# A change to a kernel

A Trainium2 kernel in raw Bass. Each change is traced through the code before it is run; then its result is given, and at the end why.

## The inputs

From the reference program:

~~~python
D_MODEL = 1024
BATCH = 1
SEQ = 1024
DEPTH = 2
DEC_BATCH = 8
DEC_SEQ = 8
PAST_LEN = 4096
PAGE_SIZE = 128
F32 = jnp.float32
EPS = 1e-6
N_EVEN = (DEPTH + 1) // 2
N_ODD = DEPTH // 2
GLA_HEADS = 4
GLA_DK = 64
GLA_DV = 128
GLA_RANK = 16
GLA_TAU = 16.0
GLA_CHUNK = 64
GLA_QK = GLA_HEADS * GLA_DK
GLA_VW = GLA_HEADS * GLA_DV
MLA_HEADS = 8
MLA_NOPE = 64
MLA_ROPE = 32
MLA_V = 64
MLA_QK = MLA_NOPE + MLA_ROPE
MLA_VW = MLA_HEADS * MLA_V
Q_LORA = 384
KV_LORA = 256
ROPE_THETA = 10000.0
Q_BLOCK = 128
EVEN_SPLITS = (GLA_QK, GLA_QK, GLA_VW, GLA_VW, GLA_RANK, Q_LORA, KV_LORA, MLA_ROPE, MLA_VW)
EVEN_IN = sum(EVEN_SPLITS)
EVEN_MIX = GLA_VW + MLA_VW
D_RNN = 1280
RNN_BLOCKS = 10
RNN_BW = D_RNN // RNN_BLOCKS
CONV_W = 4
LRU_C = 8.0
kernel_name = 'hybrid_gla_mla_rglru_step'
~~~

The reference program's inputs, by name, type and shape:

~~~text
x_prompt: float32 [1, 1024, 1024]
x_sample: float32 [8, 8, 1024]
state_gla: float32 [1, 8, 4, 64, 128]
cache_ckv: float32 [1, 320, 128, 256]
cache_kr: float32 [1, 320, 128, 32]
state_rglru_h: float32 [1, 8, 1280]
state_rglru_conv: float32 [1, 8, 3, 1280]
page_table: int32 [8, 32]
ln_even: float32 [1, 1024]
w_in_even: float32 [1, 1024, 2736]
gla_w_f2: float32 [1, 16, 256]
gla_b_f: float32 [1, 256]
gla_out_norm: float32 [1, 128]
mla_q_norm: float32 [1, 384]
mla_kv_norm: float32 [1, 256]
mla_w_uq: float32 [1, 384, 768]
mla_w_ukv: float32 [1, 256, 1024]
mla_qh_norm: float32 [1, 96]
mla_kh_norm: float32 [1, 96]
w_out_even: float32 [1, 1024, 1024]
ln_odd: float32 [1, 1024]
w_in_odd: float32 [1, 1024, 2560]
conv_w: float32 [1, 4, 1280]
conv_b: float32 [1, 1280]
rg_w_a: float32 [1, 10, 128, 128]
rg_b_a: float32 [1, 1280]
rg_w_x: float32 [1, 10, 128, 128]
rg_b_x: float32 [1, 1280]
rg_lambda: float32 [1, 1280]
w_out_odd: float32 [1, 1280, 1024]
~~~

## The kernel

This version passes the check below. Parts that the changes do not touch are left out, as marked.

~~~python
from contextlib import ExitStack
import itertools
import numpy as np
import concourse.bass as bass
from concourse import mybir
F32 = mybir.dt.float32
F32R = mybir.dt.float32r
I32 = mybir.dt.int32
ALU = mybir.AluOpType
ACT = mybir.ActivationFunctionType
X = mybir.AxisListType.X
EPS = 1e-6
P = 128
DM = 1024
KC = DM // P
SEQ = 1024
NB, NT = 8, 8
NS = NB * NT
TOK = SEQ + NS
PT = SEQ // P
TILES = PT + 1
HG, DK, DV, RANK = 4, 64, 128, 16
TAU = 16.0
CH = 64
NCH = SEQ // CH
HM, NOPE, ROPE, VD = 8, 64, 32, 64
QKD = NOPE + ROPE
QL, KVL = 384, 256
QW = HG * DK
# ... lines 30 to 36 left out
PAST, PAGE = 4096, 128
# ... lines 38 to 47 left out
HALVES = (slice(0, 64), slice(64, P))
def rows(t):
    return P if t < PT else NS
def cols(t):
    return slice(t * P, t * P + rows(t))
def over(ap, axis, n):
    a = ap.unsqueeze(axis)
    shape = list(a.shape)
    shape[axis] = n
    return a.broadcast_to(shape)
class Steps:
    def __init__(self, sem):
        self.sem, self.n = sem, 0
# ... lines 61 to 64 left out
class Core:
    def __init__(self, nc, ctx):
        self.nc, self.ctx, self.kept = nc, ctx, {}
# ... lines 68 to 70 left out
        self.pool_steps = Steps(self.sem("pool_steps"))
    def inverse_root(self, pool, x):
        return pool.tensor_tensor(x, x, self.mhalf[0:x.shape[0], :].broadcast_to(list(x.shape)), ALU.pow)
    def sem(self, name):
        handle = self.nc.alloc_semaphore(name=name, num=self.spare.pop(0) if self.spare else None)
        self.own.append(handle)
        return handle
# ... lines 78 to 95 left out
    def sb(self, ctx, name, shape, dt=F32, side="left"):
        return ctx.enter_context(self.nc.sbuf_tensor(name, shape, dt, side=side))
    def ps(self, ctx, name, shape):
        return ctx.enter_context(self.nc.psum_tensor(name, shape, F32))
# ... lines 100 to 103 left out
    def table(ctx, name, shape, rows_of=False):
# ... lines 105 to 127 left out
        step = c.dve_steps
# ... lines 129 to 139 left out
def norm_transpose(c, layer, src, gain, xh, xl, load_constants=None, wait_constants=None, prepare=None):
# ... lines 141 to 143 left out
    with ExitStack() as ctx:
# ... lines 145 to 148 left out
        sq = c.sb(ctx, tag + "sq", [P, DM])
# ... lines 150 to 159 left out
        with nc.Block() as block:
# ... lines 161 to 170 left out
            def _(act):
# ... lines 172 to 176 left out
                def high(t):
                    n = first + t
                    act.wait_ge(gained, n + 1)
                    split_high(act, xh[:, :, cols(t)], whole[:, n % 2, :, 0:rows(t)]).then_inc(high_made, 1)
# ... lines 181 to 195 left out
            def _(dve):
# ... lines 197 to 203 left out
                for t in range(TILES):
# ... lines 205 to 208 left out
                    dve.tensor_tensor(whole[:, n % 2, :, 0:rows(t)], pt[(first + t) % 2][:, :, 0:rows(t)],
                                      over(gain[:, :], 2, rows(t)), ALU.mult).then_inc(gained, 1)
# ... lines 211 to 233 left out
def project_even(c, d, xh, xl, gla_in, qm, km, et):
    first_sem = len(c.own)
    nc = c.nc
    v, qk, fa = gla_in
    RAW, PARTS = 2, 10
    blocks = [(C_Q, 512), (C_V, VW), (C_GA, VW), (C_CQ, QL), (C_CK, KVROW), (C_GB, VW)]
    with ExitStack() as ctx:
# ... lines 241 to 267 left out
        before = {u: n for n, (u, _, _) in enumerate(spilled)}
# ... lines 269 to 275 left out
        with nc.Block() as block:
# ... lines 277 to 287 left out
            def _(dve):
# ... lines 289 to 301 left out
                def floor(i):
                    dve.wait_ge(made, units.index(("f", i)) + 1)
                    dve.tensor_scalar(g[:, :], flat(i), c.b_f[:, i:i + 1], 0.0, ALU.add, ALU.min).then_inc(floored, 1)
# ... lines 305 to 307 left out
                    dve.sem_inc(summed, 1)
# ... lines 309 to 311 left out
                    dve.tensor_tensor(qm[:, i, :], qk[:, i, :], qm[:, i, :], ALU.mult).then_inc(scaled, 1)
                    dve.wait_ge(exped, 4 * i + 2)
                    dve.tensor_tensor(km[:, i, :], qk[:, 2 + i, :], km[:, i, :], ALU.mult).then_inc(scaled, 1)
                    dve.wait_ge(exped, 4 * i + 3)
                    dve.wait_ge(scaled, 4 * i + 2)
                    dve.tensor_tensor(qk[:, i, :], qk[:, i, :], e[:, :], ALU.mult).then_inc(scaled, 1)
# ... lines 318 to 320 left out
                    dve.tensor_tensor(qk[:, 2 + i, :], qk[:, 2 + i, :], end[:, :], ALU.mult).then_inc(scaled, 1)
# ... lines 322 to 329 left out
            def _(pe):
                for u, (b, i) in enumerate(units):
# ... lines 332 to 352 left out
                    else:
                        n = blocks[b][1]
                        for k in range(KC):
# ... lines 356 to 358 left out
                            for part, (x, w) in enumerate(((xh, wh), (xh, wl), (xl, wh))):
                                mm = pe.matmul(z[0:rows(i), 0, 0:n], x[:, k, cols(i)], w[:, m % PARTS, 0:n],
# ... lines 361 to 364 left out
                    if b in last_of and i == last_of[b]:
                        pe.wait_ge(made, u + 1)
                        pe.sem_inc(w_used, 1)
            @block.scalar
            def _(act):
# ... lines 370 to 396 left out
                act.activation(fh[:, KC * RANK:], c.ones[:, :], ACT.Copy, scale=0.0)
# ... lines 398 to 401 left out
                for u, (b, i) in enumerate(units):
# ... lines 403 to 410 left out
                    elif b in (0, "fa"):
                        m = P if b == 0 else RANK
                        dst = qk[:, i, :] if b == 0 else fa[:, :]
                        scale = DK ** -0.5 if b == 0 and i < 2 else 1.0
                        act.activation(dst[:, 0:2 * third].rearrange("p (a n) -> p a n", a=2), z[0:m, 0:2, 0:third],
                                       ACT.Copy, scale=scale)
                        act.activation(dst[:, 2 * third:], z[0:m, 2, 0:TOK - 2 * third], ACT.Copy, scale=scale)\
                           .then_inc(kept, 1)
                    else:
# ... lines 420 to 427 left out
                        done = act.activation(dst, z[0:r, 0, 0:blocks[b][1]], ACT.Silu if b in (2, 5) else ACT.Copy)
                        done.then_inc(kept, 1)
                        if b >= 2:
                            act.wait_ge(kept, u + 1)
                            name, lo, hi = places[b]
                            act.dma_start(d[name][cols(i), lo:hi], dst).then_inc(stored[n % 2], 16)
# ... lines 434 to 441 left out
def gla(c, d, big, ga, v, qk, qm, km, et, cqk, lat):
    first_sem = len(c.own)
    nc = c.nc
    with ExitStack() as ctx:
        csq = c.sb(ctx, "csq", [P, QL])
        cm = c.sb(ctx, "gla_causal", [P, P])
        cms = c.sb(ctx, "gla_causal_s", [NS, NS])
# ... lines 449 to 456 stand in the diff
        qz = c.sb(ctx, "gla_qz", [P, 2, NB, NS])
        kz = c.sb(ctx, "gla_kz", [NS, NB, QW])
# ... lines 459 to 465 stand in the diff
        k_made, k_kept = c.sem("k_made"), c.sem("k_kept")
        u_made, s_made = c.sem("u_made"), c.sem("s_made")
        z_made, zk_made = c.sem("z_made"), c.sem("zk_made")
# ... lines 469 to 479 stand in the diff
                for dst, name in ((cm, "gla_causal"), (cms, "gla_causal_s"), (rm, "gla_rows")):
                    sp.dma_start(dst[:, :], d[name]).then_inc(masks_in, 16)
                for t in range(TILES):
# ... lines 483 to 499 stand in the diff
                    if t >= 1:
                        pe.wait_ge(a_kept, t)
                    for h in range(HG):
                        w = HALVES[h % 2]
                        mm = pe.matmul(pa[h % 2][0:rows(t), h // 2, 0:rows(t)], km[w, h // 2, cols(t)],
                                       qm[w, h // 2, cols(t)], start=True, stop=True)
                    mm.then_inc(a_made, 1)
                    if t >= 1:
                        pe.wait_ge(k_kept, t)
                    for i in range(2):
                        mm = pe.transpose(pk[0:rows(t), i * P:(i + 1) * P], qk[:, 2 + i, cols(t)],
                                          c.ident[:, :])
                    mm.then_inc(k_made, 1)
                def updates(t):
                    pe.wait_ge(k_kept, t + 1)
# ... lines 515 to 521 stand in the diff
                            mm = pe.matmul(pu[n % 2][w, h // 2, :], k_tok[s, t % 2, h * DK:(h + 1) * DK],
                                           v[s, t, h * DV:(h + 1) * DV], start=True, stop=True)
                        mm.then_inc(u_made, 1)
                def turn(t):
                    pe.wait_ge(o_done, t + 1)
                    if t >= 1:
                        pe.wait_ge(x_kept, t)
                    for h in range(HG):
                        mm = pe.transpose(px[:, h, 0:rows(t)], o[0:rows(t), t % 2, h * DV:(h + 1) * DV],
                                          c.ident[0:rows(t), 0:rows(t)])
                    mm.then_inc(x_made, 1)
                scores(0)
# ... lines 534 to 554 stand in the diff
                    if t + 1 < PT:
# ... lines 556 to 577 stand in the diff
                                       v[0:NS, PT, h * DV:(h + 1) * DV], start=True, stop=True)
                    mm.then_inc(u_made, 1)
# ... lines 580 to 590 stand in the diff
                    pool.tensor_tensor(g4, g4, over(c.out_norm[0:rows(t), :], 1, HG), ALU.mult).then_inc(ga_scaled, 1)
                gates(0)
                gates(1)
                for t in range(TILES):
                    if t + 2 < TILES:
                        gates(t + 2)
                    r = r4[0:rows(t), t, :]
                    pool.wait_ge(o_summed, t + 1)
                    c.pool_steps(pool, pool.tensor_scalar(r, r, EPS, None, ALU.add))
                    c.inverse_root(pool, r).then_inc(o_rooted, 1)
                pool.wait_ge(latents_squared, 1)
                c.pool_steps(pool, pool.tensor_scalar(lat[:, 0:PT, 0:2], lat[:, 0:PT, 0:2], EPS, None, ALU.add))
                c.pool_steps(pool, pool.tensor_scalar(lat[0:NS, PT:, 0:2], lat[0:NS, PT:, 0:2], EPS, None, ALU.add))
                for m in (lat[:, 0:PT, 0:2], lat[0:NS, PT:, 0:2]):
                    c.pool_steps(pool, pool.tensor_tensor(m, m, over(c.mhalf[0:m.shape[0], :], 1, m.shape[1])
                                                          .broadcast_to(list(m.shape)), ALU.pow))
            @block.scalar
            def _(act):
                for t in range(TILES):
                    r = rows(t)
                    act.wait_ge(tile_in[t // 3], 96)
                    for i, (a, b) in enumerate(((0, QL), (QL, QL + KVL), (QL + KVL, QL + KVROW))):
                        n = (QL, KVL, QKD)[i]
                        c.act_steps(act, act.activation(csq[0:r, 0:b - a], cqk[0:r, t, a:b], ACT.Square,
# ... lines 615 to 625 stand in the diff
                        act.activation(big[:, 0:4, cols(t - 1)], px[:, :, 0:P], ACT.Copy).then_inc(x_kept, 1)
                act.wait_ge(x_made, TILES)
                act.activation(big[:, 0:4, cols(PT)], px[:, :, 0:NS], ACT.Copy).then_inc(x_kept, 1)
            @block.vector
            def _(dve):
                step = c.dve_steps
                dve.wait_ge(masks_in, 48)
                def keep(t):
                    r = rows(t)
                    dve.wait_ge(a_made, t + 1)
                    if t >= 2:
                        dve.wait_ge(o_made, t - 1)
                    mask = cm if t < PT else cms
                    step(dve, dve.scalar_tensor_tensor(out=a_sb[0:r, t % 2, 0:HG:2, 0:r], in0=pa[0][0:r, :, 0:r],
                                                       scalar=3e38, in1=over(mask[0:r, :], 1, 2),
                                                       op0=ALU.min, op1=ALU.mult))
                    dve.scalar_tensor_tensor(out=a_sb[0:r, t % 2, 1:HG:2, 0:r], in0=pa[1][0:r, :, 0:r], scalar=3e38,
                                             in1=over(mask[0:r, :], 1, 2), op0=ALU.min, op1=ALU.mult)\
                       .then_inc(a_kept, 1)
                    dve.wait_ge(k_made, t + 1)
                    if t >= 2:
                        dve.wait_ge(u_made, 2 * (t - 1))
                    dve.tensor_copy(k_tok[0:r, t % 2, :], pk[0:r, :]).then_inc(k_kept, 1)
# ... lines 649 to 667 stand in the diff
                    dve.tensor_reduce(r4[0:r, t, :], sq[0:r, :].rearrange("p (h n) -> p h n", h=HG), X, ALU.add)\
                       .then_inc(o_summed, 1)
                def finish(t):
                    r = rows(t)
                    dve.wait_ge(o_rooted, t + 1)
# ... lines 673 to 683 stand in the diff
                    keep(t + 1)
                    if t >= 1:
# ... lines 686 to 692 stand in the diff
                        last.then_inc(z_made, 1)
# ... lines 694 to 700 stand in the diff
                last.then_inc(zk_made, 1)
                finish(PT - 1)
                sums(PT)
                dve.wait_ge(o_made, TILES)
                for b in range(NB):
                    state(NCH + b)
                finish(PT)
    c.retire(first_sem)
def rotate(dve, step, out, x, a, b, rot, each=False):
    n, h = x.shape[1], ROPE // 2
    def r(lo, hi):
        return rot[:, :, lo:hi] if each else over(rot[:, lo:hi], 1, n)
# ... lines 713 to 715 left out
    return dve.tensor_tensor(out, a, b, ALU.add)
def mla_heads(c, d, cqk, lat, QT, QS, KT, VB):
    first_sem = len(c.own)
    nc = c.nc
    with ExitStack() as ctx:
# ... lines 721 to 731 left out
        pt = c.ps(ctx, "mla_pt", [P, HM, P])
        pq = c.ps(ctx, "mla_pq", [P, 2, 512])
        pkv = c.ps(ctx, "mla_pkv", [P, 2, 512])
        ph = c.ps(ctx, "mla_ph", [P, HM, P])
# ... lines 736 to 741 left out
        state_out = c.shared("gla_state_out")
        h_summed, h_rooted = c.sem("h_summed"), c.sem("h_rooted")
        def kv4(n):
            return pkv[0:n, :, :].rearrange("p a (h w) -> p a h w", w=NOPE + VD)
        def four(ap):
            return ap.rearrange("p (a h) w -> p a h w", a=2)
# ... lines 748 to 754 stand in the diff
                    sp.wait_ge(cn_made, t + 1)
                    dst = d["ckv_p"][cols(t), :] if t < PT else d["ckv_s"]
                    sp.dma_start(dst, cqk[0:rows(t), t, QL:QL + KVL]).then_inc(ckv_out, 16)
                sp.wait_ge(ckv_out, 16 * TILES)
# ... lines 759 to 810 left out
            @block.gpsimd
            def _(pool):
                for t in range(TILES):
                    pool.wait_ge(h_summed, t + 1)
# ... lines 815 to 821 stand in the diff
                        act.wait_ge(qkv_made, t - 1)
                    act.activation(cT[:, t % 2, :, 0:rows(t)], pt[:, 0:5, 0:rows(t)], ACT.Copy).then_inc(ct_kept, 1)
                def heads(t):
                    act.wait_ge(q_turned, t + 1)
                    act.activation(QT[:, :, cols(t)] if t < PT else QS[:, :, :], ph[0:QKD, :, 0:rows(t)], ACT.Copy)\
                       .then_inc(QT_kept, 1)
                    if t < PT:
                        act.wait_ge(k_turned, t + 1)
                        act.activation(KT[:, :, cols(t)], pt[0:QKD, :, 0:rows(t)], ACT.Copy).then_inc(KT_kept, 1)
                latents(0)
                for t in range(TILES):
# ... lines 833 to 840 left out
                    act.activation(four(q[0:r, t % 2]), pq4, ACT.Copy)
                    act.activation(four(sqq[0:r, :, :]), pq4, ACT.Square, scale=QKD ** -0.5).then_inc(q_kept, 1)
                    if t + 1 < TILES:
                        latents(t + 1)
                    if t < PT:
                        act.activation(VB[0:r, t, :].rearrange("p (a h w) -> p a h w", a=2, w=VD),
                                       kv4(r)[:, :, :, NOPE:], ACT.Copy)
                    act.activation(four(sqk[0:r, :, :]), kv4(r)[:, :, :, 0:NOPE], ACT.Square, scale=QKD ** -0.5)
                    act.activation(four(k[0:r, t % 2, :, 0:NOPE]), kv4(r)[:, :, :, 0:NOPE], ACT.Copy).then_inc(kv_kept, 1)
# ... lines 850 to 853 left out
            def _(dve):
                step = c.dve_steps
                def latents(t):
                    r = rows(t)
                    dve.scalar_tensor_tensor(out=cqk[0:r, t, 0:QL], in0=cqk[0:r, t, 0:QL], scalar=lat[0:r, t, 0:1],
                                             in1=c.q_norm[0:r, :], op0=ALU.mult, op1=ALU.mult)
                    ckv = cqk[0:r, t, QL:QL + KVL]
                    dve.scalar_tensor_tensor(out=ckv, in0=ckv, scalar=lat[0:r, t, 1:2],
# ... lines 862 to 868 stand in the diff
                    step(dve, dve.tensor_tensor(g, cqk[0:r, tt, QL + KVL:], over(c.kh_norm[0:r, NOPE:], 1, n), ALU.mult))
                    step(dve, rotate(dve, step, g, g, ta[0:r, 0:n, :], tb[0:r, 0:n, :], c.rot[0:r, tt, :], True))
                for t in range(TILES):
                    r = rows(t)
# ... lines 873 to 877 left out
                    step(dve, dve.tensor_reduce(rq, sqq[0:r, :, :], X, ALU.add))
                    step(dve, dve.tensor_scalar(rq, rq, EPS, None, ALU.add))
                    dve.wait_ge(kv_kept, t + 1)
                    step(dve, dve.tensor_reduce(rk, sqk[0:r, :, :], X, ALU.add))
                    dve.tensor_scalar(rk, rk, lat[0:r, t, 2:3], EPS, ALU.add, ALU.add).then_inc(h_summed, 1)
                    step(dve, dve.tensor_tensor(qt, qt, over(c.gq[0:r, :], 1, HM), ALU.mult))
                    dve.wait_ge(h_rooted, t + 1)
                    step(dve, dve.tensor_tensor(qt, qt, over(rq, 2, QKD), ALU.mult))
                    step(dve, rotate(dve, step, qt[:, :, NOPE:], qt[:, :, NOPE:], ta[0:r, :, :], tb[0:r, :, :],
                                     c.rot[0:r, t, :]))
                    if t < PT:
                        dve.tensor_tensor(kt[:, :, 0:NOPE], kt[:, :, 0:NOPE], over(rk, 2, NOPE), ALU.mult)
                        step(dve, dve.tensor_tensor(kt[:, :, NOPE:], over(krr[0:r, t, :], 1, HM), over(rk, 2, ROPE),
# ... lines 891 to 897 left out
                    dve.sem_inc(heads_made, 1)
    c.retire(first_sem)
def prompt_attention(c, d, big, QT, KT, VB, gb, wk, nmask):
# ... lines 901 to 906 left out
    last_of = {i: n for n, (i, h) in enumerate(units)}
# ... lines 908 to 920 left out
    with ExitStack() as ctx:
# ... lines 922 to 927 left out
        s = [c.ps(ctx, f"att_s{i}", [P, 2 * 512]) for i in range(2)]
        pt = [c.ps(ctx, f"att_pt{i}", [P, 4, P]) for i in range(2)]
        po = [c.ps(ctx, f"att_po{i}", [P, 512]) for i in range(2)]
# ... lines 931 to 942 left out
        with nc.Block() as block:
# ... lines 944 to 950 left out
            def _(pe):
                def score(n):
# ... lines 953 to 955 left out
                    for e in range(HEADS[i]):
                        for a in range(0, (i + 1) * P, 512):
                            w = min(512, (i + 1) * P - a)
                            mm = pe.matmul(heads(n)[:, e, a:a + w], QT[:, h + e, cols(i)], KT[:, h + e, a:a + w],
# ... lines 960 to 1006 left out
            def _(act):
                def keep_out(i):
                    act.wait_ge(o_turned, PT - i)
                    act.activation(big[:, 4:8, cols(i)], pt[outs[i] % 2][:, :, :], ACT.Copy).then_inc(o_kept, 1)
# ... lines 1011 to 1071 left out
def page_queries(c, d, QS, wk, nmask, WQ, qhl, QR, M, ACC, table, rotp, cp, kr, pages_in):
    first_sem = len(c.own)
    nc = c.nc
    with ExitStack() as ctx:
# ... lines 1076 to 1093 left out
        with nc.Block() as block:
# ... lines 1095 to 1152 left out
            def _(act):
                step = c.act_steps
                act.wait_ge(pe_done, 1)
                act.activation(wkT[:, :, :], p4[0:NOPE, :, :], ACT.Copy).then_inc(act_done, 1)
                act.wait_ge(pe_done, 3)
                step(act, act.activation(ckT[:, :, :], pc[:, 0:2, :], ACT.Copy))
                act.activation(krT[:, :], pc[0:ROPE, 2, :], ACT.Copy).then_inc(act_done, 1)
# ... lines 1160 to 1165 left out
            def _(dve):
                step = c.dve_steps
                dve.tensor_copy(rep[:, :, :, :], over(c.qs_tok[:, :, NOPE:], 2, GP)).then_inc(dve_done, 1)
# ... lines 1169 to 1183 left out
                dve.sem_inc(parts_made, 1)
# ... lines 1185 to 1190 left out
                dve.sem_inc(dve_done, 1)
# ... lines 1192 to 1195 left out
                dve.sem_inc(queries_split, 1)
# ... lines 1197 to 1200 left out
                dve.tensor_tensor(sn[:, :, :].rearrange("p b n -> p (b n)"), sn[:, :, :].rearrange("p b n -> p (b n)"),
                                  nmask[:, :], ALU.add).then_inc(dve_done, 1)
# ... lines 1203 to 1216 left out
def paged(c, d, WQ, qhl, QR, M, ACC, table, rotp, cp, kr, pages_in):
# ... lines 1218 to 1231 left out
    with ExitStack() as ctx:
# ... lines 1233 to 1239 left out
        sq = c.sb(ctx, "sq_p", [P, 2, HM, NOPE])
# ... lines 1241 to 1253 left out
        pk = [c.ps(ctx, f"pg_k{i}", [P, 2, 512]) for i in range(2)]
        prs = c.ps(ctx, "pg_r", [P, 512])
        po = c.ps(ctx, "pg_o", [P, 512])
# ... lines 1257 to 1269 left out
        with nc.Block() as block:
# ... lines 1271 to 1278 left out
            def _(pool):
# ... lines 1280 to 1286 left out
                def keys(g):
# ... lines 1288 to 1300 left out
                    pool.sem_inc(rotated, 1)
# ... lines 1302 to 1310 left out
            def _(pe):
# ... lines 1312 to 1354 left out
                def after(b, l):
                    if l == AT["turn"]:
# ... lines 1357 to 1359 left out
                        pe.transpose(po[0:HQ, 0:P], mg[:, 0, :], c.ident[:, :]).then_inc(max_turned, 1)
                    if l == AT["spread"]:
                        pe.wait_ge(diag_made, b + 1)
                        pe.matmul(po[:, P:P + HQ], c.ones[0:HQ, :], dg[:, :], start=True, stop=True).then_inc(spread, 1)
# ... lines 1364 to 1366 left out
                    if l == AT["fold"]:
                        pe.wait_ge(values_kept, b + 1)
                        pe.matmul(po[0:HQ, 0:KVL + 1], fold[:, :], av[:, :], start=True, stop=True).then_inc(folded, 1)
# ... lines 1370 to 1386 left out
            def _(act):
                def keep_keys(g):
# ... lines 1389 to 1391 left out
                    act.activation(krT[:, g % 2, :], turned_keys, ACT.Copy).then_inc(krT_kept, 1)
                def high(p):
# ... lines 1394 to 1396 left out
                    act.activation(ch[:, p % CS, :, :], pc[p % 2][:, :, :], ACT.Copy).then_inc(high_kept, 1)
                def squares(p):
# ... lines 1399 to 1402 left out
                    act.activation(sq[:, p % 2, :, :].rearrange("p (a h) w -> p a (h w)", a=2), pk[p % 2][:, :, 0:WIDE],
                                   ACT.Square, scale=QKD ** -0.5).then_inc(squared, 1)
                    if l == 0 and b >= 2:
                        act.wait_ge(valued, U * (b - 1))
                    act.activation(s1[:, b % 2, l, :].rearrange("p (a n) -> p a n", a=2), pk[p % 2][:, :, WIDE:WIDE + HQ // 2],
                                   ACT.Copy).then_inc(scores_kept, 1)
                def after(b, l):
# ... lines 1410 to 1416 left out
                    if l == AT["keep"]:
# ... lines 1418 to 1420 left out
                        act.activation(av[:, :], po[:, 0:KVL + 1], ACT.Copy).then_inc(values_kept, 1)
# ... lines 1422 to 1435 left out
            def _(dve):
# ... lines 1437 to 1440 left out
                dve.sem_inc(prepared, 1)
# ... lines 1442 to 1445 left out
                def sums(p):
                    dve.wait_ge(squared, p + 1)
                    dve.tensor_reduce(ss[:, p // NPG % 2, p % NPG, :], sq[:, p % 2, :, :], X, ALU.add).then_inc(summed, 1)
# ... lines 1449 to 1460 left out
                def after(b, l):
# ... lines 1462 to 1482 left out
                    if l in AT["biggest"]:
# ... lines 1484 to 1489 left out
                        else:
# ... lines 1491 to 1494 left out
                            dve.sem_inc(mg_made, 1)
# ... lines 1496 to 1505 left out
                    if l in AT["shift"]:
                        dve.wait_ge(spread, b + 1)
                        part = quarter(s, AT["shift"].index(l))
                        dve.tensor_tensor(part, part, over(po[:, P:P + HQ], 1, Q4), ALU.subtract).then_inc(shifted, 1)
                    if l == AT["add"]:
                        dve.wait_ge(folded, b + 1)
                        dve.wait_ge(corr_made, b + 1)
                        dve.scalar_tensor_tensor(out=ACC[:, b + 1, :], in0=ACC[:, b + 1, :], scalar=corr[:, b % 2:b % 2 + 1],
                                                 in1=po[0:HQ, 0:KVL + 1], op0=ALU.mult, op1=ALU.add).then_inc(added, 1)
# ... lines 1515 to 1529 left out
def finish_even(c, d, big, wk, ACC, w, residual, result, gain, first):
# ... lines 1531 to 1534 left out
    with ExitStack() as ctx:
# ... lines 1536 to 1549 left out
        py = [c.ps(ctx, f"out0_py{i}", [P, 2, 512]) for i in range(2)]
        p4 = c.ps(ctx, "po_4", [P, 2, 512])
        pv = c.ps(ctx, "po_v", [P, 512])
        px = c.ps(ctx, "po_x", [P, 4, NS])
# ... lines 1554 to 1563 left out
        with nc.Block() as block:
# ... lines 1565 to 1645 left out
            def _(act):
                def x(t):
# ... lines 1648 to 1651 left out
                    split_high(act, xh[:, t % 2, :, 0:rows(t)], big[:, :, cols(t)]).then_inc(x_high, 1)
# ... lines 1653 to 1657 left out
                for t in range(TILES):
# ... lines 1659 to 1666 left out
                    act.sem_inc(n_squared, 1)
                    act.wait_ge(n_rooted, t + 1)
                    act.activation(xn[0:r, :], y[0:r, t % 2, :], ACT.Copy, scale=ri[0:r, t:t + 1]).then_inc(normed, 1)
            @block.vector
            def _(dve):
# ... lines 1672 to 1690 left out
                def gains(t):
                    r = rows(t)
                    dve.wait_ge(n_turned, t + 1)
                    dve.tensor_tensor(big[:, :, cols(t)], p4.rearrange("p a (k n) -> p (a k) n", n=P)[:, :, 0:r],
                                      over(gain[:, :], 2, r), ALU.mult).then_inc(gained, 1)
                x(1)
                for t in range(TILES):
# ... lines 1698 to 1706 left out
                    dve.tensor_tensor(y[0:r, t % 2, :], py[t % 2][0:r, :, :].rearrange("p a n -> p (a n)"),
                                      xs[0:r, t % 2, :], ALU.add).then_inc(summed, 1)
# ... lines 1709 to 1714 left out
                    if t == 2:
                        dve.wait_ge(ob_turned, 1)
                        dve.tensor_copy(big[:, 4:8, SEQ:TOK], px[:, :, :]).then_inc(sample_made, 1)
                gains(PT)
def rglru_and_out(c, d, xh, xl, x, yT, first, w8, w, residual, result):
    nc = c.nc
    HIST = CW - 1
    with ExitStack() as ctx:
# ... lines 1723 to 1751 left out
        u_kept, g_kept, conv, a_made = c.sem("u_kept"), c.sem("g_kept"), c.sem("conv"), c.sem("rg_a_made")
# ... lines 1753 to 1778 left out
        with nc.Block() as block:
            @block.sync
            def _(sp):
# ... lines 1782 to 1807 left out
                sp.wait_ge(a_made, 2 * RB)
# ... lines 1809 to 1822 left out
            def _(pool):
# ... lines 1824 to 1840 left out
                pool.tensor_copy(xoh[0][:, 0:LAST, :], yT[:, 0:LAST, cols(0)]).then_inc(x01_high, 1)
                pool.wait_ge(x01_high, 1)
                split_low(pool, xol[0][:, 0:LAST, :], yT[:, 0:LAST, cols(0)], xoh[0][:, 0:LAST, :]).then_inc(x01_low, 1)
# ... lines 1844 to 1847 left out
                pool.tensor_copy(xoh[1][:, 0:LAST, :], yT[:, 0:LAST, cols(1)]).then_inc(x01_high, 1)
                pool.wait_ge(x01_high, 2)
                split_low(pool, xol[1][:, 0:LAST, :], yT[:, 0:LAST, cols(1)], xoh[1][:, 0:LAST, :]).then_inc(x01_low, 1)
# ... lines 1851 to 1903 left out
            def _(act):
# ... lines 1905 to 1914 left out
                with act.Fori(0, RB // 2) as i:
                    for s in range(2):
# ... lines 1917 to 1922 left out
                        act.activation(up[:, HIST + 2 * third:], pz[0][:, 2, 0:last], ACT.Copy).then_inc(u_kept, 1)
# ... lines 1924 to 1933 left out
                        act.activation(a[:, :], r[:, :], ACT.Exp, scale=sp8[:, 0, bass.ds(n, 1)]).then_inc(a_made, 1)
                        act.activation(th[:, :], r[:, :], ACT.Tanh, scale=sp8[:, 1, bass.ds(n, 1)]).then_inc(a_made, 1)
# ... lines 1936 to 1942 left out
                for t in range(2):
                    split_high(act, xoh[t][:, LAST, :], yT[:, LAST, cols(t)]).then_inc(xo_high, 1)
                for t in range(2, TILES):
                    act.wait_ge(made_o, t - 1)
                    split_high(act, xoh[t % 2][:, :, 0:rows(t)], yT[:, :, cols(t)]).then_inc(xo_high, 1)
            @block.vector
            def _(dve):
                step = c.dve_steps
                dve.sem_inc(w_low, 2)
                dve.sem_inc(y_made, 2)
                dve.sem_inc(u_kept, 1)
                dve.sem_inc(g_kept, 1)
                dve.sem_inc(gates, 2)
# ... lines 1956 to 1975 left out
                dve.sem_inc(prep, 1)
# ... lines 1977 to 1979 left out
                def chain(i, s, then=False):
# ... lines 1981 to 2007 left out
                    if then:
                        dve.sem_inc(up_free, 1)
                        for q in range(EARLY, 6):
                            low(q)
                    dve.wait_ge(a_made, 2 * n + 2)
# ... lines 2013 to 2016 left out
                    dve.sem_inc(b_in, 1)
# ... lines 2018 to 2047 left out
                for t in range(2):
                    dve.wait_ge(xo_high, t + 1)
                    split_low(dve, xol[t][:, LAST, :], yT[:, LAST, cols(t)], xoh[t][:, LAST, :]).then_inc(xo_low, 1)
                for t in range(TILES):
# ... lines 2052 to 2056 left out
                    dve.tensor_tensor(y[t % 2][0:m, 0:DM], pz[t % 2][0:m, 0:2, :].rearrange("p a n -> p (a n)"),
                                      res[t % 2][0:m, 0:DM], ALU.add).then_inc(summed, 1)
# ... lines 2059 to 2061 left out
def program(nc, d):
    with ExitStack() as outer:
# ... lines 2064 to 2070 left out
        both = outer.enter_context(ExitStack())
        with ExitStack() as layer:
            constants_of = constants_in_sbuf(c, d, layer)
            with ExitStack() as even:
                lasting = even.enter_context(ExitStack())
                sample = even.enter_context(ExitStack())
                with ExitStack() as m:
                    lat = c.sb(m, "latent_roots", [P, TILES, 3])
                    with ExitStack() as g:
                        v = c.sb(g, "v", [P, TILES, VW])
                        qk = c.sb(g, "qk", [P, 4, TOK])
# ... lines 2082 to 2084 left out
                        et = c.sb(g, "et", [P, 2, NCH + NB])
# ... lines 2086 to 2092 left out
                        big = c.sb(both, "big", [P, KC, TOK], F32, "right")
# ... lines 2094 to 2134 left out
def constants():
# ... lines 2136 to 2141 left out
    pos = np.concatenate([np.arange(SEQ), PAST + np.arange(NS) % NT, np.zeros(P - NS)])
# ... lines 2143 to 2212 left out
~~~

## The check

Each version is built for the chip and then run in the instruction-level simulator with its race detector on. The run must end, and the outputs must be finite and agree with the reference within bounds. A version can fail by a data race, a semaphore race, a deadlock, NaN or inf, wrong values, a read of memory that it has not written, or a refusal by the build. The simulator fills memory that was never written with NaN and refuses most reads of bytes that still belong to an earlier tile. The race detector takes semaphore waits and drains, with what follows from them, as order. Queue order serves between TensorE's matmuls and transposes, except in the row-tile case below; on another engine it does not order a compute instruction's write after an earlier compute instruction's read, whatever the distance. It also counts as data races, when nothing orders them, two engines on one PSUM bank and 32-partition quadrant, reads included; two matmuls from different row tiles of one tiling mode into one bank and quadrant; and two Pool instructions in which different Q7 cores both read or both write the same 16 partitions, the cores being counted from each operand's start partition. A wait on an engine's compute instruction covers its earlier compute instructions. Most reads of SBUF or PSUM bytes last written under another tensor's name are refused, padding included.

## Change 1, to the kernel above

~~~diff
--- before.py
+++ after.py
@@ -449,8 +449,8 @@
         rm = c.sb(ctx, "gla_row_mask", [NS, NB])
         a_sb = c.sb(ctx, "a_sb", [P, 2, HG, P])
         k_tok = c.sb(ctx, "k_tok", [P, 2, QW])
-        S = c.sb(ctx, "S", [P, 4, 2, 2, DV])
-        S0 = c.sb(ctx, "S0", [P, NB, 2, 2, DV])
+        S = c.sb(ctx, "S", [P, 4, 2, DV])
+        S0 = c.sb(ctx, "S0", [P, NB, 2, DV])
         sq = c.sb(ctx, "gla_sq", [P, VW])
         o = c.sb(ctx, "gla_o", [P, 2, VW])
         r4 = c.sb(ctx, "gla_r4", [P, TILES, HG])
@@ -459,7 +459,7 @@
         pa = [c.ps(ctx, f"pa{i}", [P, 2, P]) for i in range(2)]
         pk = c.ps(ctx, "pk", [P, QW])
         pu = [c.ps(ctx, f"pu{i}", [P, 2, DV]) for i in range(2)]
-        pos = [c.ps(ctx, f"po{i}", [P, HG, DV]) for i in range(2)]
+        pos = c.ps(ctx, "gla_po", [P, 2, 2, 2, DV])
         px = c.ps(ctx, "px", [P, HG, P])
         gla_in, masks_in = c.sem("gla_in"), c.sem("gla_masks_in")
         a_made, a_kept = c.sem("a_made"), c.sem("a_kept")
@@ -469,11 +469,13 @@
         o_made, o_squared, o_done = c.sem("o_made"), c.sem("o_squared"), c.sem("o_done")
         x_made, x_kept = c.sem("gx_made"), c.sem("gx_kept")
         state_out = c.shared("gla_state_out")
-        s_zeroed, ga_scaled = c.sem("s_zeroed"), c.sem("ga_scaled")
+        q_zeroed, ga_scaled = c.sem("q_zeroed"), c.sem("ga_scaled")
         tile_in = [c.sem(f"gla_tile_in{i}") for i in range(3)]
         o_summed, o_rooted = c.sem("o_summed"), c.sem("o_rooted")
         latents_squared = c.sem("latents_squared")
         NC = NCH + NB
+        def heads_of(ap):
+            return ap.rearrange("p (i a) n -> p a i n", a=2)
         with nc.Block() as block:
             @block.sync
             def _(sp):
@@ -483,17 +485,14 @@
                     r = rows(t)
                     sp.dma_start(ga[0:r, t, :], d["ga"][cols(t), :]).then_inc(tile_in[t // 3], 16)
                     sp.dma_start(cqk[0:r, t, :], d["cqk"][cols(t), :]).then_inc(tile_in[t // 3], 16)
-                sp.wait_ge(s_zeroed, 2)
-                for i, w in enumerate(HALVES):
-                    sp.dma_start(S0[w, :, :, i, :], d["state_gla"][w]).then_inc(gla_in, 16)
+                sp.dma_start(S0[:, :, :, :], d["state_gla"]).then_inc(gla_in, 16)
                 for part in tile_in:
                     sp.wait_ge(part, 96)
                 sp.dma_start(d["kr_p"].rearrange("(t p) n -> p t n", p=P), cqk[:, 0:PT, QL + KVL:]).then_inc(state_out, 16)
                 sp.dma_start(d["kr_s"], cqk[0:NS, PT, QL + KVL:]).then_inc(state_out, 16)
-                sp.wait_ge(s_made, 4 * NC)
-                for i, w in enumerate(HALVES):
-                    sp.dma_start(d["gla_state"][w, 0], S[w, NCH % 4, :, i, :]).then_inc(state_out, 16)
-                    sp.dma_start(d["gla_state"][w, 1:], S0[w, :, :, i, :]).then_inc(state_out, 16)
+                sp.wait_ge(s_made, 2 * NC)
+                sp.dma_start(d["gla_state"][:, 0], S[:, NCH % 4, :, :]).then_inc(state_out, 16)
+                sp.dma_start(d["gla_state"][:, 1:], S0[:, :, :, :]).then_inc(state_out, 16)
             @block.tensor
             def _(pe):
                 def scores(t):
@@ -515,7 +514,7 @@
                     for par in range(2):
                         n = 2 * t + par
                         if n >= 2:
-                            pe.wait_ge(s_made, 4 * (n - 1))
+                            pe.wait_ge(s_made, 2 * (n - 1))
                         s = slice(par * CH, par * CH + CH)
                         for h in range(HG):
                             w = HALVES[h % 2]
@@ -534,21 +533,22 @@
                 updates(0)
                 for t in range(PT):
                     scores(t + 1)
-                    po = pos[t % 2]
+                    po = pos[:, :, t % 2]
                     pe.wait_ge(a_kept, t + 1)
                     if t >= 2:
                         pe.wait_ge(o_done, t - 1)
-                    pe.wait_ge(s_made, 4 * (2 * t + 1))
                     for h in range(HG):
-                        pe.matmul(po[:, h, :], a_sb[:, t % 2, h, :], v[:, t, h * DV:(h + 1) * DV],
-                                  start=(h == 0), stop=True, skip_group_check=True)
+                        pe.matmul(po[:, h % 2, h // 2, :], a_sb[:, t % 2, h, :], v[:, t, h * DV:(h + 1) * DV],
+                                  start=(h < 2), stop=True, skip_group_check=True)
+                    pe.wait_ge(s_made, 2 * (2 * t + 1))
                     for par in range(2):
                         n = 2 * t + par
                         if n:
                             for i in range(2):
-                                mm = pe.matmul(po[HALVES[par], 2 * i:2 * i + 2, :],
-                                               qk[:, i, t * P + par * CH:t * P + par * CH + CH],
-                                               S[:, n % 4, i, :, :], start=False, stop=True, skip_group_check=True)
+                                for a, w in enumerate(HALVES):
+                                    mm = pe.matmul(po[HALVES[par], a, i, :],
+                                                   qk[w, i, t * P + par * CH:t * P + par * CH + CH],
+                                                   S[w, n % 4, i, :], start=False, stop=True, skip_group_check=True)
                     mm.then_inc(o_made, 1)
                     if t >= 1:
                         turn(t - 1)
@@ -556,22 +556,23 @@
                         updates(t + 1)
                 pe.wait_ge(a_kept, PT + 1)
                 pe.wait_ge(z_made, 1)
-                po = pos[PT % 2]
+                po = pos[:, :, PT % 2]
                 pe.wait_ge(o_done, PT - 1)
-                pe.wait_ge(gla_in, 32)
+                pe.wait_ge(gla_in, 16)
                 for i in range(2):
                     for b in range(NB):
-                        pe.matmul(po[0:NS, 2 * i:2 * i + 2, :], qz[:, i, b, :], S0[:, b, i, :, :],
-                                  start=(i == 0 and b == 0), stop=True, skip_group_check=True)
+                        for a, w in enumerate(HALVES):
+                            pe.matmul(po[0:NS, a, i, :], qz[w, i, b, :], S0[w, b, i, :],
+                                      start=(i == 0 and b == 0), stop=True, skip_group_check=True)
                 for h in range(HG):
-                    mm = pe.matmul(po[0:NS, h, :], a_sb[0:NS, PT % 2, h, 0:NS], v[0:NS, PT, h * DV:(h + 1) * DV],
+                    mm = pe.matmul(po[0:NS, h % 2, h // 2, :], a_sb[0:NS, PT % 2, h, 0:NS], v[0:NS, PT, h * DV:(h + 1) * DV],
                                    start=False, stop=True, skip_group_check=True)
                 mm.then_inc(o_made, 1)
                 turn(PT - 1)
                 pe.wait_ge(zk_made, 1)
                 for b in range(NB):
                     n = NCH + b
-                    pe.wait_ge(s_made, 4 * (n - 1))
+                    pe.wait_ge(s_made, 2 * (n - 1))
                     for h in range(HG):
                         w = HALVES[h % 2]
                         mm = pe.matmul(pu[n % 2][w, h // 2, :], kz[:, b, h * DK:(h + 1) * DK],
@@ -580,11 +581,7 @@
                 turn(PT)
             @block.gpsimd
             def _(pool):
-                c.pool_steps(pool, pool.memset(S[:, :, :, :, :], 0.0))
-                pool.sem_inc(s_zeroed, 1)
-                c.pool_steps(pool, pool.memset(qz[:, :, :, :], 0.0))
-                c.pool_steps(pool, pool.memset(S0[:, :, :, :, :], 0.0))
-                pool.sem_inc(s_zeroed, 1)
+                pool.memset(qz[:, :, :, :], 0.0).then_inc(q_zeroed, 1)
                 def gates(t):
                     g4 = ga[0:rows(t), t, :].rearrange("p (h n) -> p h n", h=HG)
                     pool.wait_ge(tile_in[t // 3], 96)
@@ -615,11 +612,11 @@
                                                         scale=n ** -0.5, accum_out=lat[0:r, t, i:i + 1]))
                     if t == PT:
                         act.sem_inc(latents_squared, 1)
-                    po = pos[t % 2]
                     act.wait_ge(o_made, t + 1)
                     if t >= 1:
                         act.wait_ge(o_summed, t)
-                    act.activation(sq[0:r, :], po[0:r, :, :].rearrange("p h n -> p (h n)"), ACT.Square,
+                    act.activation(sq[0:r, :].rearrange("p (a n) -> p a n", a=2),
+                                   pos[0:r, :, t % 2, :, :].rearrange("p a i n -> p a (i n)"), ACT.Square,
                                    scale=DV ** -0.5).then_inc(o_squared, 1)
                     if t >= 1:
                         act.wait_ge(x_made, t)
@@ -649,19 +646,18 @@
                 def state(n):
                     dve.wait_ge(u_made, n + 1)
                     if n:
-                        dve.wait_ge(s_made, 4 * n)
+                        dve.wait_ge(s_made, 2 * n)
                     if NCH > n >= 4:
                         dve.wait_ge(o_made, (n - 4 + 1) // 2 + 1)
                     for i in range(2):
-                        for hh, w in enumerate(HALVES):
-                            if n == 0:
-                                dve.tensor_copy(S[w, 1, i, hh, :], pu[0][w, i, :]).then_inc(s_made, 1)
-                                continue
-                            old = S[w, n % 4, i, hh, :] if n < NCH else S0[w, n - NCH, i, hh, :]
-                            new = S[w, (n + 1) % 4, i, hh, :] if n < NCH else old
-                            dve.scalar_tensor_tensor(out=new, in0=old, scalar=et[w, i, n:n + 1],
-                                                     in1=pu[n % 2][w, i, :], op0=ALU.mult, op1=ALU.add)\
-                               .then_inc(s_made, 1)
+                        if n == 0:
+                            dve.tensor_copy(S[:, 1, i, :], pu[0][:, i, :]).then_inc(s_made, 1)
+                            continue
+                        old = S[:, n % 4, i, :] if n < NCH else S0[:, n - NCH, i, :]
+                        new = S[:, (n + 1) % 4, i, :] if n < NCH else old
+                        dve.scalar_tensor_tensor(out=new, in0=old, scalar=et[:, i, n:n + 1],
+                                                 in1=pu[n % 2][:, i, :], op0=ALU.mult, op1=ALU.add)\
+                           .then_inc(s_made, 1)
                 def sums(t):
                     r = rows(t)
                     dve.wait_ge(o_squared, t + 1)
@@ -673,11 +669,11 @@
                     dve.wait_ge(ga_scaled, t + 1)
                     if t >= 2:
                         dve.wait_ge(x_made, t - 1)
-                    ov = o[0:r, t % 2, :].rearrange("p (h n) -> p h n", h=HG)
-                    step(dve, dve.tensor_tensor(ov, pos[t % 2][0:r, :, :], over(r4[0:r, t, :], 2, DV), ALU.mult))
+                    ov = heads_of(o[0:r, t % 2, :].rearrange("p (h n) -> p h n", h=HG))
+                    step(dve, dve.tensor_tensor(ov, pos[0:r, :, t % 2, :, :],
+                                                over(r4[0:r, t, :].rearrange("p (a i) -> p a i", a=2), 3, DV), ALU.mult))
                     dve.tensor_tensor(o[0:r, t % 2, :], o[0:r, t % 2, :], ga[0:r, t, :], ALU.mult).then_inc(o_done, 1)
                 keep(0)
-                dve.wait_ge(s_zeroed, 1)
                 state(0)
                 state(1)
                 for t in range(PT):
@@ -686,7 +682,7 @@
                         finish(t - 1)
                     sums(t)
                     if t == 0:
-                        dve.wait_ge(s_zeroed, 2)
+                        dve.wait_ge(q_zeroed, 1)
                         for b in range(NB):
                             last = dve.tensor_copy(qz[:, :, b, b * NT:(b + 1) * NT],
                                                    qk[:, 0:2, SEQ + b * NT:SEQ + (b + 1) * NT])
@@ -694,7 +690,7 @@
                     if t + 1 < PT:
                         state(2 * t + 2)
                         state(2 * t + 3)
-                dve.wait_ge(gla_in, 32)
+                dve.wait_ge(gla_in, 16)
                 dve.wait_ge(k_kept, TILES)
                 for b in range(NB):
                     last = dve.tensor_scalar(kz[:, b, :], k_tok[0:NS, PT % 2, :], rm[:, b:b + 1], None, ALU.mult)
@@ -748,7 +744,7 @@
         with nc.Block() as block:
             @block.sync
             def _(sp):
-                sp.wait_ge(state_out, 96)
+                sp.wait_ge(state_out, 64)
                 sp.dma_start(wuq[:, :, :], d["mla_w_uq"].rearrange("(k p) n -> p k n", p=P)).then_inc(wq_in, 16)
                 sp.dma_start(wukv[:, :, :], d["mla_w_ukv"].rearrange("(k p) n -> p k n", p=P)).then_inc(wkv_in, 16)
                 for t in range(TILES):
@@ -815,7 +811,7 @@
                     c.inverse_root(pool, rqk[0:rows(t), t % 2].rearrange("p a h -> p (a h)")).then_inc(h_rooted, 1)
             @block.scalar
             def _(act):
-                act.wait_ge(state_out, 96)
+                act.wait_ge(state_out, 64)
                 def latents(t):
                     act.wait_ge(cn_turned, t + 1)
                     if t >= 2:
@@ -862,7 +858,7 @@
                                              in1=c.kv_norm[0:r, :], op0=ALU.mult, op1=ALU.mult).then_inc(cn_made, 1)
                 latents(0)
                 latents(1)
-                dve.wait_ge(state_out, 96)
+                dve.wait_ge(state_out, 64)
                 for tt, r in ((slice(0, PT), P), (slice(PT, TILES), NS)):
                     n = tt.stop - tt.start
                     g = krr[0:r, tt, :]
~~~

### Trace

**Step 1. Inventory of the hunks.**
- S goes from [P,4,2,2,DV] to [P,4,2,DV], and S0 from [P,NB,2,2,DV] to [P,NB,2,DV].
- Two PSUM tensors `po0`/`po1`, each [P,HG,DV], become one `gla_po` [P,2,2,2,DV], indexed (a, t parity, i, n).
- `s_zeroed` is replaced by `q_zeroed`, and `heads_of` is added.
- sync: S0 arrives in one DMA. The final wait is `2 * NC`, and two state stores replace four.
- PE `updates`: the s_made threshold becomes 2 per state.
- PE main loop: the intra-chunk matmuls move ahead of the s_made wait. The state matmuls split into K=64 halves.
- PE sample tile: K=64 halves, with `gla_in` at 16.
- Pool: the memsets of S and S0 go, and the qz memset increments `q_zeroed`.
- ACT Square reads `pos[0:r, :, t % 2, :, :]`.
- DVE `state`: two full-partition operations. `finish` uses permuted heads. Waits on the zeroing and on `gla_in` change.
- mla_heads: `state_out` goes from 96 to 64 in three places.

**Step 2. Counts.** `state(n)` now issues one increment for each i, so 2 per state. Before `state(n)`, `wait_ge(s_made, 2 * n)` asks for all states 0..n-1: n=1 gives 2, n=23 gives 46. sync waits for 2*24 = 48, which is exactly the total. PE `updates` at n=2 waits for 2, so state(0) has read pu[0]. `gla_in` receives one DMA, 16. `state_out` gets kr_p, kr_s and two stores, 4*16 = 64. All three consumers ask for 64, so these close.

**Step 3. Are S and S0 read unwritten after the memsets went?** state(0) writes `S[:, 1, i, :]` on all 128 partitions for both i, from pu[0], whose halves w are both written by the four heads. state(1) reads slot 1 and writes slot 2. The last prompt state, n=15, writes slot 16%4 = 0, and `NCH % 4` is 0. S0 is filled whole by the DMA. PE waits `gla_in` 16, and DVE waits 16 before state(16). No gap remains. qz still needs zeros: the Pool memset increments `q_zeroed`, DVE waits for it, and PE waits on z_made.

**Step 4. Head order.** Head h goes to a = h%2, i = h//2. Square writes sq a-major, so r4 slots are (a,i). `finish` reads r4 as "(a i)", and `heads_of` maps h=(i a) to (a,i), so the scale and output line up. `ga` and `o` remain in plain head order for the second multiply. Values agree. Each operand has the partition dimension and at most three free ones, and DVE has just one PSUM tensor input.

**Step 5. Banks of gla_po.** Bytes per partition: the a stride is 2*2*128*4 = 2048, the parity stride 1024, the i stride 512. From a bank boundary, a=0 is one bank and a=1 the next. Each bank holds both parities. Formerly each parity had 4*128*4 = 2048 bytes, a bank of its own. With a start 1024 bytes off a boundary, parity 1 of a=0 would share a bank with parity 0 of a=1, so parities still mix.

The split by a serves the K=64 matmuls: rows 0-63 write a=0 and rows 64-127 write a=1, so the state matmuls of different row tiles use different banks. The question is what the shared parities do to the readers.

**Step 6. PE tile t against the readers of tile t-1.** Take t=1. PE issued tile 0 into parity 0, with o_made=1. ACT then runs Square(0) after `act.wait_ge(o_made, t + 1)`, reading parity 0 in both banks.

PE continues with updates(1) and scores(2), waits a_kept 2, skips the o_done wait (t<2), and writes `po[:, h % 2, h // 2, :]` at parity 1 in the same two banks. a_kept 2 comes from keep(1), in DVE iteration 0 before sums(0), so it does not imply o_squared. updates(1) starts at n=2 and waits s_made 2, then 4 at n=3: states 0 and 1, both issued before the DVE loop. Its `k_kept` 2 is also from keep(1). None of these covers Square(0).

The s_made wait of 2*3 = 6 would cover it, since state(2) follows sums(0), which waits on o_squared. That wait now stands after the intra-chunk matmuls. PE writes and ACT reads on one bank and quadrant are therefore unordered.

**Step 7. DVE finish against PE.** finish(0) runs in DVE iteration 1, after keep(2), whose `a_made` 3 comes from scores(2), ahead of PE's tile 1 matmuls. finish(0) reads parity 0 of both banks and waits only for o_rooted and ga_scaled, plus x_made later. PE's next wait on finish(0) is in turn(0), issued after tile 1's matmuls. Nothing orders the two.

Middle trip t=4: PE waits o_done 3, finish(2), while finish(3) reads the other parity of the same banks. The same pair recurs for every later t. The PSUM page of the Trainium skill says a different address in the same bank and quadrant still collides.

**Step 8. ACT against DVE.** Square(1) waits o_made 2 and o_summed 1. finish(0) needs o_rooted 1 from Pool. Both read the same banks with no mutual wait, and reads against reads count too.

**Step 9. Start flags.** `start=(h < 2)` clears bits in each bank once. The other parity's sums are complete, and later matmuls accumulate or overwrite properly. In the sample tile, the first start for each a does the same. Data is not cleared, so nothing fails numerically here.

**Step 10. Row tiles in the sample tile.** `qz[w, i, b, :]` with a=1 uses rows 64-127 and writes bank a=1, partitions 0-63. The `a_sb[0:NS, ...]` matmul for h=1 or 3 has K=64 on rows 0-63 and writes the same bank and quadrants. Both are 64 by 64, and no wait lies between. Queue order does not serve across row tiles of one tiling mode in one bank and quadrant, so this is a second conflict of the same class.

**Step 11. Forecast.** Every wait can be met by its increments, reads are covered and values line up. What is met first is the sharing of banks between the two parities: around t=1, PE's writes beside ACT's Square(0) or DVE's finish(0). The missing order does not depend on schedule. The row-tile pair in the sample tile comes later. The expected report is a data race on a PSUM bank.

Verdict before the run: it fails with a data race (chance of passing: 3 in 100).

### Result

The version failed with a data race.

~~~text
PsumBankConflict: PSUM bank conflict (core 0): Activation READ(gla_po) and the earlier PE WRITE(gla_po) both use PSUM bank 5, partitions 0-31, and nothing orders them: the earlier instruction is PE instruction #1563 and engine Activation is only synchronized with PE instructions through #1546.
Prior Instruction I-2687 :  PE Matmult out=[dt.float32@gla_po_set+384:[[1024, 128], [1, 128]]] in=[dt.float32@v_set+768:[[4608, 128], [1, 128]], dt.float32@a_sb_set+768:[[1024, 128], [1, 128]]] start_tensor_calc=False stop_tensor_calc=True tile_size=(128, 128) tile_position=(0, 0) 
Current Instruction I-3112 : ACT Activation wait:S[o_made]>=1 out=[dt.float32@gla_sq_set:[[512, 128], [1, 512]]] in=[dt.float32@gla_po_set:[[1024, 128], [512, 2], [1, 256]], 0, 0.08838834764831845, 0] func=ActivationFunctionType.Square  update:S[o_squared]++1
~~~

## Trying a fix

Step 6 found it: PE #1563, the h=2 matmul of tile 1 at gla_po+384, meets Square(0) on bank 5; Activation is synchronized through #1546. PE must await finish(t-1), which also orders step 8's readers. Step 10's row tiles need a completion wait.

~~~diff
--- before.py
+++ after.py
@@ -471,4 +471,5 @@
         state_out = c.shared("gla_state_out")
         q_zeroed, ga_scaled = c.sem("q_zeroed"), c.sem("ga_scaled")
+        halves_made = c.sem("gla_halves_made")
         tile_in = [c.sem(f"gla_tile_in{i}") for i in range(3)]
         o_summed, o_rooted = c.sem("o_summed"), c.sem("o_rooted")
@@ -536,6 +537,6 @@
                     po = pos[:, :, t % 2]
                     pe.wait_ge(a_kept, t + 1)
-                    if t >= 2:
-                        pe.wait_ge(o_done, t - 1)
+                    if t >= 1:
+                        pe.wait_ge(o_done, t)
                     for h in range(HG):
                         pe.matmul(po[:, h % 2, h // 2, :], a_sb[:, t % 2, h, :], v[:, t, h * DV:(h + 1) * DV],
@@ -558,11 +559,13 @@
                 pe.wait_ge(z_made, 1)
                 po = pos[:, :, PT % 2]
-                pe.wait_ge(o_done, PT - 1)
+                pe.wait_ge(o_done, PT)
                 pe.wait_ge(gla_in, 16)
                 for i in range(2):
                     for b in range(NB):
                         for a, w in enumerate(HALVES):
-                            pe.matmul(po[0:NS, a, i, :], qz[w, i, b, :], S0[w, b, i, :],
-                                      start=(i == 0 and b == 0), stop=True, skip_group_check=True)
+                            mm = pe.matmul(po[0:NS, a, i, :], qz[w, i, b, :], S0[w, b, i, :],
+                                           start=(i == 0 and b == 0), stop=True, skip_group_check=True)
+                mm.then_inc(halves_made, 1)
+                pe.wait_ge(halves_made, 1)
                 for h in range(HG):
                     mm = pe.matmul(po[0:NS, h % 2, h // 2, :], a_sb[0:NS, PT % 2, h, 0:NS], v[0:NS, PT, h * DV:(h + 1) * DV],
~~~

Waiting for o_done t puts tile t's writes after Square(t-1) and finish(t-1); o_made then puts Square(t) after finish(t-1). DVE reaches finish(t-1) using only scores and turns already issued, so no cycle appears. The completion wait separates the sample row tiles. Remaining risks are the extra semaphore and the order between full-array and 64-row matmuls on the same bytes; neither appears likely to fail. Chance of passing: 85 in 100.

The patched version passed the check.

The pass confirms that waiting for `finish(t-1)` closes the reported conflict, though the patched version was not run on a chip; it does not prove the `halves_made` wait alone. The patch cures the fault but gives up overlap: from tile 1, `o_done` t already implies the later `s_made` wait. "using only scores and turns" is false: `keep(t + 1)` also waits on `o_made` and `u_made`. The matmuls that meet those waits stand ahead of tile t's in PE's queue, so there is still no cycle.

## Why change 1 failed

The deciding rule, in the check and on the PSUM page of the Trainium skill, is that two engines on one bank and quadrant need an order, whatever the address. Before the change each parity had its own 2048-byte tensor, and the `s_made` wait stood before the first matmuls. For the sample tile the rule is that queue order does not serve across row tiles of one tiling mode in one bank and quadrant. By that page coinciding accesses of two engines raise error 1004 and mostly give the reader wrong data, and coinciding matmuls of two row tiles give error 1004 or silently wrong sums.

The trace in hindsight. Steps 5 and 6 decided it, down to the pair reported. The message alone does not settle step 5's alignment doubt, since Square(0) also reads from +512, which would share a bank with +384 if the start were 1024 bytes off. Bank 5 does fit the five PSUM tensors declared before `gla_po`, one bank each, which puts its start on a boundary. The parities mix either way. Steps 7 and 8 were not reported separately; in the patched version the parities still share banks, and the `o_done` wait orders both pairs. Step 10's row-tile pair was not reported either. It follows from the check's rule, and the patched version waits exactly there, but no run shows it alone.

To carry over. When double-buffered PSUM tensors are merged into one, compute each index's byte stride and check that the buffer parity, not just another axis, selects the 2 KiB bank; where it does not, any two accesses by different engines to one bank and quadrant need an order across the parities, reads against reads included. If a wait is also moved past the first matmuls, list which reads of the other parity it had been ordering.
